# A change to a kernel

A Trainium2 kernel in Tile. Each change is traced through the code before it is run; then its result is given, and at the end why.

## The inputs

From the reference program:

~~~python
D_MODEL = 1024
BATCH = 1
SEQ = 512
DEPTH = 2
CHUNK = 64
N_META = 16
PAD_FRONT = 128 - N_META
Q_BLOCK = 128
NORM_EPS = 1e-6
NEG_INF = -1e30
A_HEADS = 8
A_DIM = 64
IDX_HEADS = 8
IDX_DIM = 64
IDX_SCALE = (IDX_DIM ** -0.5) * (IDX_HEADS ** -0.5)
TOPK_MAX = 256
B_HEADS = 4
B_DK = 64
B_DV = 128
GLA_GATE_RANK = 16
GLA_TAU = 16.0
C_HEADS = 4
C_DK = 64
C_DV = 128
ROPE_BASE = 10000.0
D_HEADS = 8
D_DIM = 64
REL_BUCKETS = 32
REL_MAX_DIST = 128
SPLIT_AB = (A_HEADS * A_DIM, A_HEADS * A_DIM, A_HEADS * A_DIM, A_HEADS * A_DIM,
            IDX_HEADS * IDX_DIM, IDX_DIM, IDX_HEADS,
            B_HEADS * B_DK, B_HEADS * B_DK, B_HEADS * B_DV, B_HEADS * B_DV, GLA_GATE_RANK)
SPLIT_CD = (C_HEADS * C_DK, C_HEADS * C_DK, C_HEADS * C_DV, C_HEADS * C_DV,
            D_HEADS * D_DIM, D_HEADS * D_DIM, D_HEADS * D_DIM, D_HEADS * D_DIM)
W_AB = sum(SPLIT_AB)
W_CD = sum(SPLIT_CD)
MIX_AB = A_HEADS * A_DIM + B_HEADS * B_DV
_drawn_inputs = setup_inputs
def setup_inputs(seed: int = 0) -> dict:
    key = jax.random.key(seed)
    ks = jax.random.split(key, 11)
    n_even = (DEPTH + 1) // 2
    n_odd = DEPTH // 2
    f32 = jnp.float32
    nrm = lambda k, shape, fan: jax.random.normal(k, shape, f32) * fan ** -0.5
    return {
        'x': jax.random.normal(ks[0], (BATCH, SEQ, D_MODEL), f32),
        'meta_tokens': jax.random.normal(ks[1], (N_META, D_MODEL), f32),
        'rel_bias': 0.1 * jax.random.normal(ks[2], (REL_BUCKETS, A_HEADS), f32),
        'norm_g': 1.0 + 0.02 * jax.random.normal(ks[3], (DEPTH, D_MODEL), f32),
        'final_g': 1.0 + 0.02 * jax.random.normal(ks[4], (D_MODEL,), f32),
        'w_in_ab': nrm(ks[5], (n_even, D_MODEL, W_AB), D_MODEL),
        'gla_gate_w2': nrm(ks[6], (n_even, GLA_GATE_RANK, B_HEADS * B_DK), GLA_GATE_RANK),
        'gla_gate_b': 0.1 * jax.random.normal(ks[7], (n_even, B_HEADS * B_DK), f32),
        'w_out_ab': nrm(ks[8], (n_even, MIX_AB, D_MODEL), MIX_AB),
        'w_in_cd': nrm(ks[9], (n_odd, D_MODEL, W_CD), D_MODEL),
        'w_out_cd': nrm(ks[10], (n_odd, MIX_CD, D_MODEL), MIX_CD),
    }
def setup_inputs(seed=0):
    import zlib
    import numpy as np
    out = dict(_drawn_inputs(seed))
    spreads = {}
    factors = {'rel_bias': 8.0, 'final_g': 2.876, 'gla_gate_b': 2.713}
    for name, (base, spread) in spreads.items():
        noise = np.random.default_rng([zlib.crc32(name.encode()), seed]).standard_normal(out[name].shape)
        drawn = base * np.exp(spread * noise) if base else spread * noise
        out[name] = __import__('jax').numpy.asarray(drawn.astype(out[name].dtype))
    for name, factor in factors.items():
        out[name] = (out[name] * factor).astype(out[name].dtype)
    return out
~~~

## The kernel

This version passes the check below. Parts that the changes do not touch are left out, as marked.

~~~python
import math
from contextlib import ExitStack
import concourse.bass as bass
import concourse.tile as tile
from concourse import mybir
from concourse.masks import make_identity
from concourse._compat import with_exitstack
F32 = mybir.dt.float32
F32R = mybir.dt.float32r
I32 = mybir.dt.int32
AF = mybir.ActivationFunctionType
ALU = mybir.AluOpType
AX = mybir.AxisListType
P = 128
DM = 1024
KT = DM // P
NMETA = 16
SEQ = 512
T = NMETA + SEQ
NB = SEQ // P
T0 = NMETA + 2 * P
EPS = 1e-6
NEG = -1e30
MARK = -3e38
TOPK = 128
IDX_SCALE = (64 ** -0.5) * (8 ** -0.5)
AQ, AK, AV, AG, IQ, IK, IW, BQ, BK, BV, BG, BA = (
    0, 512, 1024, 1536, 2048, 2560, 2624, 2632, 2888, 3144, 3656, 4168)
CQ, CK, CV, CG, DQ, DK, DV, DG = 0, 256, 512, 1024, 1536, 2048, 2560, 3072
WCOL = P
SROW = 656
G128 = [math.exp(128.0 * math.log(1.0 - 2.0 ** (-5 - h))) for h in range(4)]
def blk(b):
    return slice(NMETA + P * b, NMETA + P * (b + 1))
class Kernel:
    def __init__(self, ctx, tc, ins, out):
# ... lines 37 to 39 left out
        pool = lambda name, **k: ctx.enter_context(tc.tile_pool(name=name, bufs=1, **k))
# ... lines 41 to 54 left out
    def name(self, s):
        self.n += 1
        return f"{s}_{self.n}"
    def acc(self):
        t = self.pp.tile([P, 1024], F32, tag="acc", bufs=2, name=self.name("acc"))
        return t[:, 512 - T0:512 - T0 + T]
    def s(self):
        return self.pp.tile([P, 512], F32, tag=self.PS["s"][0], bufs=self.PS["s"][1], name=self.name("s"))
    def tr(self):
        return self.pp.tile([P, 512], F32, tag=self.PS["tr"][0], bufs=self.PS["tr"][1], name=self.name("tr"))
    def pv(self):
        return self.pp.tile([P, 512], F32, tag=self.PS["pv"][0], bufs=self.PS["pv"][1], name=self.name("pv"))
    def st(self, dt=F32):
        return self.wk.tile([P, T], dt, tag="st", bufs=self.ST, name=self.name("st"))
    def wt(self, dt=F32):
        return self.wk.tile([P, T], dt, tag="wt", bufs=self.WT, name=self.name("wt"))
    def pt(self, dt=F32):
        return self.wk.tile([P, 512], dt, tag="pt", bufs=self.PT, name=self.name("pt"))
    def vt(self, dt=F32):
        return self.wk.tile([P, 768], dt, tag="vt", bufs=8, name=self.name("vt"))
    def lt(self, dt=F32):
        return self.wk.tile([P, T], dt, tag="lt", bufs=8, name=self.name("lt"))
    def gv(self):
        return self.wk.tile([P, 512], F32, tag="gv", bufs=2, name=self.name("gv"))
    def gt(self):
        return self.wk.tile([P, T], F32, tag="gt", bufs=self.GT, name=self.name("gt"))
    def tiny(self, shape):
        return self.sm.tile(shape, F32, tag="tiny", bufs=12, name=self.name("tiny"))
    def mid(self, shape):
        return self.sm.tile(shape, F32, tag="mid", bufs=4, name=self.name("mid"))
    ST, WT, PT, GT = 10, 10, 8, 2
    RAW, WB = 5, 5
    WEVERY, WAHEAD, WPOOL = 1, 2, 4
    NL = (2, 5)
    LASTK = 4
    XL, XC, XN, XW, PW, PL = 2, 9, (0, 1, 1, 2), (1, 3, 6, 9, 12), 2, 1
    WARM = 46
    LAG = {"a": 5, "d": 6, "t": 3, "v": 5, "n": 9, "s": 6, "k": 13}
    TOPY = 3
    PS = {"s": ("x", 3), "tr": ("x", 3), "pv": ("y", 1)}
    UNITS = ((((0, 0), (1, 144)), (((0, 0, 144), (1, 0, 272)),)),
             (((2, 0),), (((2, 0, 400),),)),
             (((3, 0),), (((3, 0, 272),), ((3, 272, 528),))))
    def hi(self, out, src, scale=None):
        self.nc.scalar.activation(out, src, AF.Copy, scale=1.0 if scale is None else scale)
    def lo(self, out, src, hi, scale=None, eng=None):
        nc = self.nc
        h = hi.bitcast(F32)
        if scale is None:
            (eng or nc.vector).tensor_tensor(out, src, h, op=ALU.subtract)
        else:
            nc.vector.scalar_tensor_tensor(out, src, scale, h, op0=ALU.mult, op1=ALU.subtract)
    COMB = "ikw"
    HALVES = (slice(0, T0), slice(T0, T))
    def plan(self):
        tiles = []
        def add(src, *cols, halves=(0, 1)):
            tiles.extend((src, c, h) for c in cols for h in halves)
        add("w_in_ab", IQ, self.COMB, *(IQ + P * p for p in range(1, 4)))
        for word in self.L1.split():
            p = int(word[1:] or 0)
            if word[0] == "V":
                add("w_in_ab", *(AV + P * f for f in range(4)))
            elif word[0] == "G":
                add("w_in_ab", BQ + P * p, BK + P * p, *(c + P * h for h in (2 * p, 2 * p + 1) for c in (BV, BG)))
            elif word[0] == "A":
                add("w_in_ab", *(c + P * p for c in (AQ, AK, AG)))
        add("w_out_ab", *(P * f for f in range(KT)), halves=(1, 0))
        for word in self.L2.split():
            p = int(word[1:] or 0)
            if word[0] == "V":
                add("w_in_cd", *(DV + P * f for f in range(4)))
            elif word[0] == "R":
                add("w_in_cd", CQ + P * p, CK + P * p, *(c + P * h for h in (2 * p, 2 * p + 1) for c in (CV, CG)))
            elif word[0] == "S":
                add("w_in_cd", *(c + P * p for c in (DQ, DK, DG)))
        for n in range(2):
            add("w_out_cd", n, halves=[4, 5, 6, 7, 0, 1, 2, 3])
        return tiles
    def load(self):
        nc = self.nc
        if not self.tiles:
            return
        src, col, i = key = self.tiles.pop(0)
        raw = self.wp.tile([P, 512], F32, tag="raw", bufs=self.RAW, name=self.name("raw"))
# ... lines 140 to 142 left out
        else:
# ... lines 144 to 149 left out
            for at, lo, n in cols:
                nc.sync.dma_start(r[:, :, at:at + n], w[:, lo:lo + n].rearrange("(k p) c -> p k c", p=P))
        self.raws.append((key, raw))
    def split_next(self):
        nc = self.nc
        if not self.raws:
            return
        key, raw = self.raws.pop(0)
        wh = self.wp.tile([P, 512], F32R, tag="wh", bufs=self.WB, name=self.name("wh"))
        wl = self.wp.tile([P, 512], F32R, tag="wl", bufs=self.WB, name=self.name("wl"))
        if self.nw < self.PW:
            nc.gpsimd.tensor_scalar(wh, raw, 1.0, 1.0, op0=ALU.mult, op1=ALU.mult)
        else:
            self.hi(wh, raw)
        self.nw += 1
        pool = self.nw <= self.PL or self.nw * self.WPOOL % 8 < self.WPOOL
        self.lo(wl, raw, wh, eng=nc.gpsimd if pool else nc.vector)
        self.ready.append((key, wh, wl))
        self.load()
    def weights(self, *key):
        if not self.ready:
            self.split_next()
        k, wh, wl = self.ready.pop(0)
        assert k == key, (k, key)
        if key[0] == "w_out_cd":
            return wh, wl
        return [x.rearrange("p (k c) -> p k c", k=KT // 2) for x in (wh, wl)]
    def begin(self, src, col, xh, xl, frames=False, order=range(KT)):
# ... lines 178 to 181 left out
        if frames:
            a = self.pp.tile([P, 1024], F32, tag="acc", bufs=2, name=self.name("acc"))[:, :SEQ]
# ... lines 184 to 187 left out
        def products(ks, cols=None, tick=True):
            for k in ks:
                if ws[k // 4] is None:
                    ws[k // 4] = self.weights(src, col, k // 4)
                wh, wl = ws[k // 4]
                for i, (w, x) in enumerate(((wh, xh), (wh, xl), (wl, xh))):
                    for c in parts if cols is None else [cols]:
                        nc.tensor.matmul(a[:, c.start - c0:c.stop - c0], w[:, k % 4, :], x[:, k, c],
                                         start=k == order[0] and i == 0, stop=k == order[-1] and i == 2)
                if tick:
                    self.tick(1 if cols is None else (cols.stop - cols.start) / T)
        return a, products
    def project(self, *args, **kw):
        a, products = self.begin(*args, **kw)
        products(list(kw.get("order", range(KT))))
        return a
    def add(self, steps, wait=1, name=None):
        self.chains.append([self.now + wait, steps, name])
    def tick(self, n=1):
        self.owed += n
        while self.owed >= 1:
            self.owed -= 1
            self.now += 1
            if self.now % self.WEVERY == 0 and len(self.ready) < self.WAHEAD:
                self.split_next()
            due = [c for c in self.chains if c[0] <= self.now]
# ... lines 214 to 220 left out
    def wait(self, t):
        while self.now < t:
            yield t - self.now
    def finish(self, name=None):
        for _ in range(10000):
            if not any(name is None or c[2] == name for c in self.chains):
                return
            self.tick()
        raise AssertionError(name)
    def transpose(self, out, in_):
        n, p0 = in_.shape[0], in_.start_partition
        p0 = p0() if callable(p0) else p0
        self.nc.tensor.transpose(out, in_, self.ident[p0:p0 + n, p0:p0 + n])
    def consts(self):
        nc, ins = self.nc, self.ins
        nc.scalar.preload_act_table_set("natural_log_exp_and_others")
        self.ident = self.cp.tile([P, P], F32, name="ident")
# ... lines 238 to 241 left out
        self.one = self.cp.tile([P, 1], F32, name="one")
        nc.vector.memset(self.one, 1.0)
        self.eps = self.cp.tile([P, 1], F32, name="eps")
        nc.vector.memset(self.eps, EPS)
        self.gains = self.cp.tile([P, 18], F32, name="gains")
        self.g = self.gains[:, :16].rearrange("p (l k) -> p l k", l=2)
        self.gb = self.gains[:, 16:18]
    def late_consts(self):
        nc, ins = self.nc, self.ins
        def load(name, shape, src, dt=F32):
            t = self.cp.tile(shape, dt, name=name)
            nc.sync.dma_start(t, src, allow_slow_non_contiguous=True)
            return t
        self.ones = self.cp.tile([P, P], F32, name="ones")
        nc.gpsimd.memset(self.ones, 1.0)
        self.w2 = self.cp.tile([P, 256], F32, name="w2")
# ... lines 258 to 263 left out
        self.attm = [self.cp.tile([NMETA, NMETA], F32, name=f"attm{i}") for i in range(2)]
        for t in self.attm:
            nc.gpsimd.memset(t, 0.0)
        self.ptm = self.cp.tile([96, 512], F32R, name="ptm")
    def rstd(self, out, ms, n):
        nc = self.nc
        nc.scalar.activation(out, ms, AF.Ln, bias=self.eps[:out.shape[0], 0:1], scale=1.0 / n)
        nc.scalar.activation(out, out, AF.Exp, scale=-0.5)
    def load_x(self):
        nc, ins = self.nc, self.ins
        self.hh = self.big.tile([P, KT, T], F32R, tag="hh", name=self.name("hh"))
        self.hl = self.big.tile([P, KT, T], F32R, tag="hl", name=self.name("hl"))
# ... lines 276 to 293 left out
        def square(b):
            n = NMETA if b is None else P
            ss = self.tiny([P, 2])
            junk = self.wt()
            x0, x1 = xs[b]
            nc.scalar.activation(junk[:n, :512], x0[:n], AF.Square, accum_out=ss[:n, 0:1])
            junk = self.wt()
            nc.vector.scalar_tensor_tensor(junk[:n, :512], x1[:n], 1.0, x1[:n], op0=ALU.mult, op1=ALU.mult,
                                           accum_out=ss[:n, 1:2])
            nc.vector.tensor_tensor(ms[b][:n], ss[:n, 0:1], ss[:n, 1:2], op=ALU.add)
        def norm(b):
            n = NMETA if b is None else P
            x0, x1 = xs[b]
            r = ms[b][:n]
            self.rstd(r, r, DM)
            nc.vector.tensor_scalar(x0[:n], x0[:n], r, None, op0=ALU.mult)
            nc.gpsimd.tensor_scalar(x1[:n], x1[:n], r, 1.0, op0=ALU.mult, op1=ALU.mult)
        def turn(group, t0, k):
            tr = self.s()
            j, c = k // 4, slice(P * (k % 4), P * (k % 4 + 1))
            at = 0
            for b in group:
                n = NMETA if b is None else P
                self.transpose(tr[:, at:at + n], xs[b][j][:n, c])
                at += n
            g = self.g[:, 0, k:k + 1]
            c = slice(t0, t0 + at)
            self.hi(self.hh[:, k, c], tr[:, :at], scale=g)
            self.lo(self.hl[:, k, c], tr[:, :at], self.hh[:, k, c], scale=g)
# ... lines 323 to 349 left out
    def q_stack(self, a, scale):
        e, o = self.st(F32R), self.st(F32R)
        w = a.shape[1]
        off = T - w
        e, o = e[:, off:], o[:, off:]
        self.hi(e[0:64], a[0:64], scale)
        self.hi(o[64:128], a[64:128], scale)
        self.lo(e[64:128], a[0:64], e[0:64], scale)
        self.lo(o[0:64], a[64:128], o[64:128], scale)
        return e, o, off
    def k_stack(self, a):
        e, o, l = self.st(F32R), self.st(F32R), self.st(F32R)
        self.hi(e[0:64], a[0:64])
        self.hi(o[64:128], a[64:128])
        self.hi(e[64:128], a[0:64])
        self.hi(o[0:64], a[64:128])
        self.lo(l[0:64], a[0:64], e[0:64])
        self.lo(l[64:128], a[64:128], o[64:128])
        return e, o, l
    def qk(self, out, q, k, l, odd, qs, ks):
        nc = self.nc
        r = slice(64, 128) if odd else slice(0, 64)
        nc.tensor.matmul(out, q[:, qs], k[:, ks], start=True, stop=False)
        nc.tensor.matmul(out, q[r, qs], l[r, ks], start=False, stop=True)
    def qk_banks(self, banks, q, k, kl, odd, frames=False):
        at = 0
        for prods in banks:
            s = self.s()
            n = 0
            for b, k0, k1 in prods:
                qs = slice(P * b, P * (b + 1)) if frames else blk(b)
                self.qk(s[:, n:n + k1 - k0], q, k, kl, odd, qs, slice(k0, k1))
                n += k1 - k0
            yield s[:, :n], at, prods
            at += n
    def indexer(self, first, a):
        nc = self.nc
        w = "w_in_ab"
        e, o, _ = self.q_stack(first, 1.0)
        self.ba = self.lt()
        nc.vector.tensor_copy(self.ba[64:128], a[64:128])
        ik, ikl = self.st(F32R), self.st(F32R)
        self.hi(ik[0:64], a[0:64])
        self.hi(ik[64:128], a[0:64])
        self.lo(ikl[0:64], a[0:64], ik[0:64])
        self.lo(ikl[64:128], a[0:64], ik[0:64])
        self.iw = self.big.tile([P, NB, 8], F32, tag="iw", name="iw")
        self.score = [self.lt() for _ in range(NB)]
        self.add(self.index_weights(), self.LAG["v"])
        self.add(self.index_steps(0, (e, o), ik, ikl), self.LAG["s"])
        for p in range(1, 4):
            e, o, _ = self.q_stack(self.project(w, IQ + P * p, self.hh, self.hl, frames=True), 1.0)
            self.add(self.index_steps(p, (e, o), ik, ikl), self.LAG["s"], f"i{p}")
    def index_weights(self):
        tr = self.tr()
        for b in range(NB):
            self.transpose(tr[:, 64 * b:64 * b + 64], self.ba[64:128, blk(b)])
        self.nc.vector.tensor_copy(self.iw, tr[:, :256].rearrange("p (b c) -> p b c", b=NB)[:, :, 0:8])
        yield 1
# ... lines 409 to 429 left out
    def topk(self):
# ... lines 431 to 434 left out
        for r in range(TOPK // 8):
            for b in range(NB):
                nk = NMETA + P * (b + 1)
                sc = self.score[b][:, :nk]
                m8 = self.sm.tile([P, 8], F32, tag="m8", bufs=4, name=self.name("m8"))
# ... lines 440 to 448 left out
    def bias_steps(self):
        nc, ins = self.nc, self.ins
        rb = self.cp.tile([32, 8], F32, name="rb")
        nc.sync.dma_start(rb, ins["rel_bias"])
        oh = self.wt()
        oh2 = self.wt()
        nc.sync.dma_start(oh[:32, :512], ins["c_bucket"][:, :512])
        nc.sync.dma_start(oh2[:32, :SROW - 512], ins["c_bucket"][:, 512:])
        self.reps = []
        yield 8
        s1, s2 = self.s(), self.s()
        nc.tensor.matmul(s1[:8, :512], rb, oh[:32, :512], start=True, stop=True)
        nc.tensor.matmul(s2[:8, :SROW - 512], rb, oh2[:32, :SROW - 512], start=True, stop=True)
        r = self.wt()
        r2 = self.wt()
        nc.vector.tensor_copy(r[:8, :512], s1[:8, :512])
        nc.vector.tensor_copy(r2[:8, :SROW - 512], s2[:8, :SROW - 512])
        self.rows = self.dp.tile([8, SROW], F32, name="rows")
        nc.sync.dma_start(self.rows[:, :512], r[:8, :512])
        nc.sync.dma_start(self.rows[:, 512:], r2[:8, :SROW - 512])
        for h in range(8):
            t = self.dp.tile([P, SROW], F32, name=f"rep{h}")
            row = self.rows[h:h + 1, :]
            nc.sync.dma_start(t, bass.AP(tensor=row.tensor, offset=row.offset, ap=[[0, P], [1, SROW]]))
            self.reps.append(t)
        yield 1
    def strip(self, h):
        t = self.lt()
        row = self.reps[h][0:1, :]
        src = bass.AP(tensor=row.tensor, offset=row.offset + P - 1, ap=[[SROW - 1, P], [1, T]])
        self.nc.sync.dma_start(t, src)
        return t
    def values(self, src, col):
        nc = self.nc
        vh = [self.vt(F32R) for _ in range(NB)]
        vl = [self.vt(F32R) for _ in range(NB)]
        vm = self.wk.tile([96, 512], F32R, tag="vm", bufs=1, name=self.name("vm"))
        for t in vh + vl:
            nc.gpsimd.memset(t.rearrange("p (f c) -> p f c", f=4)[:, :, 64:128].bitcast(F32), 0.0)
        early = []
        if self.second:
            for f in range(2):
                a, products = self.begin(src, col + P * f, self.hh, self.hl)
                products(range(4), self.HALVES[0])
                if f == 0:
                    self.second()
                products(range(4, KT), self.HALVES[0])
                early.append((a, products))
            self.second = None
        for f in range(4):
            if f < len(early):
                a, products = early[f]
                products(range(KT), self.HALVES[1])
            else:
                a = self.project(src, col + P * f, self.hh, self.hl)
            v = self.wt()
            nc.scalar.copy(v, a)
            self.add(self.value_steps(f, v, vh, vl, vm), self.LAG["v"], f"v{f}")
        return vh, vl, vm
    def value_steps(self, f, v, vh, vl, vm):
# ... lines 509 to 514 left out
        for b in range(NB):
            self.transpose(t[:, P * b:P * (b + 1)], v[:, blk(b)])
        heads = lambda x: x[:, 192 * f:192 * f + 192].rearrange("p (o c) -> p o c", c=64)[:, 0:3:2, :]
        for b in range(NB):
            tb = t[:, P * b:P * (b + 1)].rearrange("p (o c) -> p o c", o=2)
# ... lines 520 to 529 left out
    def vcols(self, t, p, odd):
        return t[:, 192 * p + 64 * odd:192 * p + 64 * odd + P]
    def weights_meta(self, pm, g):
        t = self.tr()
        n = 2 * P
        for i in range(2):
            self.transpose(t[:32, P * i:P * (i + 1)], pm[:, 2 * g + i].rearrange("p o c -> p (o c)"))
        c = slice(n * g, n * (g + 1))
        self.hi(self.ptm[0:32, c], t[:32, :n])
        self.hi(self.ptm[64:96, c], t[:32, :n])
        self.lo(self.ptm[32:64, c], t[:32, :n], self.ptm[0:32, c])
    TILES = ((((0, 0, 2), (1, 1, 1)),), (((0, 2, 2), (1, 2, 2)), ((2, 2, 2), (3, 3, 1))))
    def weights_turned(self, w, bank):
# ... lines 543 to 553 left out
        for j, b0, nb in bank:
            parts.append((j, b0, nb, ph[:, at:at + P * nb], pl[:, at:at + P * nb]))
            at += P * nb
        return parts
    def weighted(self, o, parts, v, p, odd, first, last):
        nc = self.nc
        vh, vl, vm = v
        if first is not None:
            c = slice(2 * P * first, 2 * P * (first + 1))
            nc.tensor.matmul(o[:, c], vm[:, P * p:P * (p + 1)], self.ptm[:, c], start=True, stop=False)
        for i, (j, b0, nb, ph, pl) in enumerate(parts):
            dst = o[:, P * b0:P * (b0 + nb)]
            xh, xl = self.vcols(vh[j], p, odd), self.vcols(vl[j], p, odd)
            nc.tensor.matmul(dst, xh, ph, start=False, stop=False)
            nc.tensor.matmul(dst, xh, pl, start=False, stop=False)
            nc.tensor.matmul(dst, xl, ph, start=False, stop=last and i == len(parts) - 1)
    def pair(self, scores, pm, v, p, gates, tmp, lag, meta=None):
        ws, turned, at = {}, {}, {}
        o = None
        for word in self.PAIR.split():
            odd, u = int(word[1]), int(word[2])
            if word[0] == "S":
                yield from scores(odd, u, ws)
                at[odd, min(u, 1)] = self.now + lag
            elif word[0] == "M":
                yield from self.wait(max(at[0, u], at[1, u]))
                self.weights_meta(pm, u)
                yield 1
            elif word[0] == "T":
                yield from self.wait(at[odd, u])
                turned[odd, u] = []
                for bank in self.TILES[u]:
                    turned[odd, u] += self.weights_turned({b: ws[odd, b] for b in (2 * u, 2 * u + 1)}, bank)
                    at[odd, u] = self.now + self.LAG["t"]
                    yield 1
                for b in (2 * u, 2 * u + 1):
                    del ws[odd, b]
            elif word[0] == "P":
                yield from self.wait(at[odd, u])
                if o is None:
                    o = self.pv()
                self.weighted(o, turned.pop((odd, u)), v, p, odd, u if odd == 0 else None, odd == 1)
                yield 1
            elif word[0] == "L" and meta:
                yield from meta(odd)
        while not gates:
            yield 1
        self.nc.vector.tensor_tensor(tmp[:, NMETA:], o, gates[0][:, NMETA:], op=ALU.mult)
        if meta:
            yield from meta(2)
    PAIR = "S00 S10 S01 S11 S02 M00 T00 T10 S12 P00 P10 L00 M01 T01 L10 T11 P01 P11"
    def new_mix(self):
        self.mx = self.big.tile([P, KT, T], F32, tag="mx", name=self.name("mx"))
    def split_mix(self, ks, frames=False):
        c = slice(NMETA, T) if frames else slice(0, T)
        for f in ks:
            self.hi(self.mh[:, f, c], self.mx[:, f, c])
            self.lo(self.ml[:, f, c], self.mx[:, f, c], self.mh[:, f, c])
    def new_parts(self):
        return [self.big.tile([P, KT, T], F32R, tag=t, name=self.name(t)) for t in ("hh", "hl")]
    def gate(self, src, col, frames=False):
        nc = self.nc
        a = self.project(src, col, self.hh, self.hl, frames=frames)
        c = slice(T - a.shape[1], T)
        t, e = self.gt(), self.wt()
        nc.scalar.activation(e[:, c], a, AF.Exp, scale=-1.0)
        nc.scalar.copy(t[:, c], a)
        nc.scalar.activation(e[:, c], e[:, c], AF.Ln, bias=self.one[:, 0:1])
        nc.scalar.activation(e[:, c], e[:, c], AF.Exp, scale=-1.0)
        nc.gpsimd.tensor_tensor(t[:, c], t[:, c], e[:, c], op=ALU.mult)
        return t
    def values_a(self):
        self.va = self.values("w_in_ab", AV)
    def attention_a(self, p):
        w = "w_in_ab"
        strips = [self.strip(2 * p + odd) for odd in range(2)]
        qe, qo, _ = self.q_stack(self.project(w, AQ + P * p, self.hh, self.hl), 0.125)
        ke, ko, kl = self.k_stack(self.project(w, AK + P * p, self.hh, self.hl))
        gates = []
        if p > 1:
            self.finish(f"a{p - 2}")
        self.add(self.attention_steps(p, (qe, qo), (ke, ko), kl, strips, gates), self.LAG["s"], f"a{p}")
        gates.append(self.gate(w, AG + P * p))
    def attention_steps(self, p, qs, ks, kl, strips, gates):
        nc = self.nc
        v = self.va
        tmp = self.mx[:, p]
        lm = self.tiny([NMETA, 2, NMETA])
        pm = self.pmt()
        def scores(odd, u, ws):
            blocks, banks = self.UNITS[u]
            q, k, strip = qs[odd], ks[odd], strips[odd]
# ... lines 646 to 683 left out
        def meta(step):
            if step == 0:
                m2 = self.tiny([NMETA, 2])
                nc.vector.tensor_reduce(m2, lm, axis=AX.X, op=ALU.max)
                nc.vector.tensor_tensor(lm, lm, m2.unsqueeze(2).broadcast_to([NMETA, 2, NMETA]), op=ALU.subtract)
                nc.scalar.activation(lm, lm, AF.Exp)
                nc.vector.tensor_reduce(m2, lm, axis=AX.X, op=ALU.add)
                nc.vector.reciprocal(m2, m2)
                nc.vector.tensor_tensor(lm, lm, m2.unsqueeze(2).broadcast_to([NMETA, 2, NMETA]), op=ALU.mult)
            elif step == 1:
                t = self.tr()
                self.transpose(t[:32, :NMETA], lm.rearrange("p o c -> p (o c)"))
                pmm = self.sm.tile([96, NMETA], F32R, tag="pmm", bufs=2, name=self.name("pmm"))
                self.hi(pmm[0:32], t[:32, :NMETA])
                self.hi(pmm[64:96], t[:32, :NMETA])
                self.lo(pmm[32:64], t[:32, :NMETA], pmm[0:32])
                mm.append(pmm)
            else:
                t = self.tr()
                nc.tensor.matmul(t[:, :NMETA], v[2][:, P * p:P * (p + 1)], mm[0], start=True, stop=True)
                nc.vector.tensor_tensor(tmp[:, :NMETA], t[:, :NMETA], gates[0][:, :NMETA], op=ALU.mult)
            yield 1
        yield from self.pair(scores, pm, v, p, gates, tmp, self.LAG["a"], meta)
    def pmt(self):
        return self.sm.tile([P, NB, 2, NMETA], F32, tag="pm", bufs=2, name=self.name("pm"))
    def head_values(self, v):
        t = self.tr()
        for b in range(NB):
            self.transpose(t[:, P * b:P * (b + 1)], v[:, blk(b)])
        vt = self.gv()
        self.nc.scalar.copy(vt, t)
        t = self.tr()
        self.transpose(t[:NMETA, :P], v[:, :NMETA])
        vm = self.sm.tile([NMETA, P], F32, tag="vm", bufs=2, name=self.name("vm"))
        self.nc.scalar.copy(vm, t[:NMETA, :P])
        return vt, vm
    def heads(self, p, w, cv, cg, steps, name, frames):
        for h in range(2):
            head = 2 * p + h
            v = self.wt()
            self.nc.scalar.copy(v, self.project(w, cv + P * head, self.hh, self.hl))
            gates = []
            if head > 1:
                self.finish(f"{name}{head - 2}")
            self.add(steps(head, slice(64 * h, 64 * h + 64), v, gates), self.LAG["v"], f"{name}{head}")
            gates.append(self.gate(w, cg + P * head, frames=frames))
    def head_norm(self, src, n, center):
        nc = self.nc
        c = src.shape[1]
        bc = lambda x: x[:n, :c].unsqueeze(2).broadcast_to([n, c, P])
        out = self.wt()
        ov = out[:n, :c * P].rearrange("p (c e) -> p c e", c=c)
# ... lines 736 to 748 left out
        return out
    def gla(self, p):
        nc = self.nc
        w = "w_in_ab"
        a = self.acc()
        for c in (slice(0, T0), slice(T0, T)):
# ... lines 755 to 777 left out
        def stack(dst, a, h, e, scale):
            r = slice(64 * h, 64 * h + 64)
            v4 = lambda x, i: x[:, NMETA:].rearrange("p (b i c) -> p b i c", b=NB, i=2)[:, :, i, :]
            nc.gpsimd.memset(dst, 0.0)
            nc.vector.scalar_tensor_tensor(dst[0:64, :NMETA], a[r, :NMETA], scale, e[r, :NMETA],
                                           op0=ALU.mult, op1=ALU.mult)
            for i in range(2):
                nc.vector.scalar_tensor_tensor(v4(dst[64 * i:64 * i + 64], i), v4(a[r], i), scale, v4(e[r], i),
                                               op0=ALU.mult, op1=ALU.mult)
# ... lines 787 to 796 left out
        self.heads(p, w, BV, BG, lambda head, r, v, gates: self.gla_steps(
            head, r, v, gates, ep, qs[head % 2], ks[head % 2], kh[head % 2]), "g", False)
    def gla_steps(self, head, r, v, gates, ep, qs, ks, kh):
        nc = self.nc
        att = self.wt()[:, :512].rearrange("p (b c) -> p b c", b=NB)
# ... lines 802 to 834 left out
        for b in range(NB):
# ... lines 836 to 839 left out
            if b < NB - 1:
                c2 = slice(P * (b + 1), P * (b + 2))
                nc.vector.scalar_tensor_tensor(ss[0:64, c2], ss[64:128, c], ep[r, e0 + 64:e0 + 65],
                                               s[64:128, c], op0=ALU.mult, op1=ALU.add)
        yield self.LAG["s"]
        o = self.pv()
        ov = o.rearrange("p (b e) -> p b e", b=NB)
# ... lines 847 to 850 left out
        on = self.head_norm(ov, P, False)
        yield self.LAG["n"]
        while not gates:
            yield 1
        self.finish_head(4 + head, on, om, gates[0])
        yield 1
    def finish_head(self, f, on, om, gate):
        nc = self.nc
        t = self.tr()
        for b in range(NB):
            self.transpose(t[:, P * b:P * (b + 1)], on[:, P * b:P * (b + 1)])
        tmp = self.mx[:, f]
        nc.vector.tensor_tensor(tmp[:, NMETA:], t, gate[:, NMETA:], op=ALU.mult)
        if om is not None:
            t = self.tr()
            self.transpose(t[:, :NMETA], om[:NMETA, :P])
            nc.vector.tensor_tensor(tmp[:, :NMETA], t[:, :NMETA], gate[:, :NMETA], op=ALU.mult)
    def residual(self, f, r):
        nc, ins = self.nc, self.ins
# ... lines 870 to 883 left out
    def out_ab(self):
        nc, ins = self.nc, self.ins
        w = "w_out_ab"
        order = [4, 5, 6, 7, 0, 1, 2, 3]
        self.finish("a2")
        self.mh, self.ml = self.new_parts()
        self.split_mix(order[:-1])
# ... lines 891 to 893 left out
        halves = self.HALVES
        begin = lambda f: self.begin(w, P * f, self.mh, self.ml, order=order)
        def residual(f):
            self.add(self.residual(f, rx[f]), name=f"x{f}")
        def finish(f, a, cols):
            self.finish(f"x{f}")
            nc.vector.tensor_tensor(self.h[f][:, cols], a[:, cols], rx[f][:, cols], op=ALU.add)
            q = sq if f == 0 else rx[f]
            nc.scalar.activation(q[:, cols], self.h[f][:, cols], AF.Square)
            if 0 < f < KT - 2:
                nc.gpsimd.tensor_tensor(sq[:, cols], sq[:, cols], q[:, cols], op=ALU.add)
        two = []
        for f in range(2):
            residual(f)
            two.append(begin(f))
            two[f][1](order[:-1])
        self.finish("a3")
        self.split_mix(order[-1:])
        for f in range(2):
            two[f][1](order[-1:])
            finish(f, two[f][0], slice(0, T))
        residual(2)
        for f in range(2, KT - 2):
            residual(f + 1)
            a, products = begin(f)
            products(order)
            finish(f, a, slice(0, T))
        residual(KT - 1)
        self.finish()
        rs = self.st()
        two = {f: begin(f) for f in (KT - 2, KT - 1)}
        def norm(i):
            c = halves[i]
            n = self.s()[:, :c.stop - c.start]
            for j, x in enumerate((sq, rx[KT - 2], rx[KT - 1])):
                nc.tensor.matmul(n, self.ones, x[:, c], start=j == 0, stop=j == 2)
            self.rstd(rs[:, c], n, DM)
            for k in range(KT):
                t = self.wt()
                nc.vector.scalar_tensor_tensor(t[:, c], self.h[k][:, c], self.g[:, 1, k:k + 1], rs[:, c],
                                               op0=ALU.mult, op1=ALU.mult)
                self.hi(self.mh[:, k, c], t[:, c])
                self.lo(self.ml[:, k, c], t[:, c], self.mh[:, k, c], eng=nc.gpsimd if k in self.NL else nc.vector)
        for i, c in enumerate(halves):
            for f, (a, products) in two.items():
# ... lines 939 to 941 left out
                products(order[4:], c)
                finish(f, a, c)
        self.hh, self.hl = self.mh, self.ml
        self.res = [[self.dp.tile([P, 512], F32, name=f"res{b}{n}") for n in range(2)] for b in range(NB)]
        self.add(self.residual_out())
        self.second = lambda: norm(1)
    def residual_out(self):
        nc = self.nc
        for n in range(2):
            for b in range(NB):
                t = self.tr()
                for j in range(4):
                    self.transpose(t[:, P * j:P * (j + 1)], self.h[4 * n + j][:, blk(b)])
                r = self.wt()
                nc.scalar.copy(r[:, :512], t)
                nc.sync.dma_start(self.res[b][n], r[:, :512])
                yield 0 if b % 2 == 0 else 1
# ... lines 959 to 972 left out
    def tables(self):
        nc, ins = self.nc, self.ins
        self.cos, self.sin = self.lt(), self.lt()
        nc.sync.dma_start(self.cos, ins["c_cos"])
        nc.sync.dma_start(self.sin, ins["c_sin"])
    def retention(self, p):
        nc, ins = self.nc, self.ins
        w = "w_in_cd"
        q = self.rotary(self.project(w, CQ + P * p, self.hh, self.hl, frames=True), 1.0)
        k = self.rotary(self.project(w, CK + P * p, self.hh, self.hl), 0.125)
        qx = self.st()
        nc.vector.tensor_tensor(qx[:, :512].rearrange("p (b c) -> p b c", b=NB),
                                q.rearrange("p (b c) -> p b c", b=NB),
                                self.xi[:, p:p + 1, :].broadcast_to([P, NB, P]), op=ALU.mult)
        kz, kzm = self.wt(), self.mid([NMETA, P])
        self.add(self.key_steps(p, k, kz, kzm), self.LAG["k"])
        self.heads(p, w, CV, CG, lambda head, r, v, gates: self.retention_steps(
            head, r, v, gates, q, k, qx, kz, kzm), "r", True)
    def key_steps(self, p, k, kz, kzm):
        nc = self.nc
        t = self.tr()
        for b in range(NB):
            self.transpose(t[:, P * b:P * (b + 1)], k[:, blk(b)])
        for h in range(2):
            tv = t.rearrange("p (b h c) -> p b h c", b=NB, h=2)[:, :, h, :]
            kv = kz[:, :512].rearrange("p (b h c) -> p b h c", b=NB, h=2)[:, :, h, :]
            nc.scalar.activation(kv, tv, AF.Copy, scale=self.zeta[:, 0, 2 * p + h:2 * p + h + 1])
        t = self.tr()
        self.transpose(t[:NMETA, :P], k[:, :NMETA])
        for h in range(2):
            nc.scalar.activation(kzm[:, 64 * h:64 * h + 64], t[:NMETA, 64 * h:64 * h + 64], AF.Copy,
                                 scale=self.zeta[:NMETA, 1, 2 * p + h:2 * p + h + 1])
        yield 1
    def retention_steps(self, head, r, v, gates, q, k, qx, kz, kzm):
        nc = self.nc
        vt, vm = self.head_values(v)
        yield 1
        h = head % 2
        d = r
        s = self.s()
        sv = s.rearrange("p (b c) -> p b c", b=NB)
        for b in range(NB):
            nc.tensor.matmul(sv[:, b], k[r, blk(b)], q[r, P * b:P * (b + 1)], start=True, stop=True)
        att = self.wt()
        av = att[:, :512].rearrange("p (b c) -> p b c", b=NB)
        nc.vector.tensor_tensor(av, sv, self.dmat[:, head:head + 1, :].broadcast_to([P, NB, P]), op=ALU.mult)
        yield 1
        s = self.s()
        nc.tensor.matmul(s[:64, 384:512], kzm[:, d], vm, start=True, stop=True)
        for b in range(NB - 1):
            nc.tensor.matmul(s[:64, P * b:P * (b + 1)], kz[:, P * b + 64 * h:P * b + 64 * h + 64],
                             vt[:, P * b:P * (b + 1)], start=True, stop=True)
        ss = self.st()
        nc.vector.tensor_copy(ss[r, 0:P], s[:64, 384:512])
        for b in range(NB - 1):
            nc.vector.scalar_tensor_tensor(ss[r, P * (b + 1):P * (b + 2)], ss[r, P * b:P * (b + 1)],
                                           G128[head], s[:64, P * b:P * (b + 1)], op0=ALU.mult, op1=ALU.add)
        yield self.LAG["s"]
        o = self.pv()
        ov = o.rearrange("p (b e) -> p b e", b=NB)
        for b in range(NB):
            c = slice(P * b, P * (b + 1))
            nc.tensor.matmul(ov[:, b], av[:, b], vt[:, c], start=True, stop=False)
            nc.tensor.matmul(ov[:, b], qx[r, c], ss[r, c], start=False, stop=True)
        on = self.head_norm(ov, P, True)
        yield self.LAG["n"]
        while not gates:
            yield 1
        self.finish_head(head, on, None, gates[0])
        yield 1
    def values_d(self):
        self.vd = self.values("w_in_cd", DV)
    def stick(self, p):
        w = "w_in_cd"
        qe, qo, _ = self.q_stack(self.project(w, DQ + P * p, self.hh, self.hl, frames=True), 0.125)
        ke, ko, kl = self.k_stack(self.project(w, DK + P * p, self.hh, self.hl))
        gates = []
        if p > 1:
            self.finish(f"d{p - 2}")
        self.add(self.stick_steps(p, (qe, qo), (ke, ko), kl, gates), self.LAG["s"], f"d{p}")
        gates.append(self.gate(w, DG + P * p, frames=True))
    def stick_steps(self, p, qs, ks, kl, gates):
        nc = self.nc
        pm = self.pmt()
        def scores(odd, u, ws):
# ... lines 1058 to 1084 left out
            yield 1
        yield from self.pair(scores, pm, self.vd, p, gates, self.mx[:, 4 + p], self.LAG["d"])
    def out_cd(self):
        nc, ins = self.nc, self.ins
        order = [4, 5, 6, 7, 0, 1, 2, 3]
        self.finish("r2")
        self.finish("d3")
        self.mh, self.ml = self.new_parts()
        self.split_mix(order[:-1], True)
# ... lines 1094 to 1096 left out
        ss = self.cp.tile([P, NB, 2], F32, name="ss")
        ys = {}
        for n in range(2):
            rs = []
            for b in range(NB):
                r = self.wt()[:, :512]
                nc.sync.dma_start(r, self.res[b][n])
                rs.append(r)
            if n == 0:
                accs = [self.pp.tile([P, 1024], F32, tag="acc", bufs=2, name=self.name("acc")) for _ in range(2)]
# ... lines 1107 to 1110 left out
            def products(b, k):
                if k not in ws:
                    ws[k] = self.weights("w_out_cd", n, k)
                wh, wl = ws[k]
                for i, (m, x) in enumerate(((self.mh, wh), (self.mh, wl), (self.ml, wh))):
                    nc.tensor.matmul(o[b], m[:, k, blk(b)], x, start=k == order[0] and i == 0,
                                     stop=k == order[-1] and i == 2)
            def sums(b):
                y, junk = ys[b, n], self.pt()
                nc.vector.tensor_tensor(y, o[b], rs[b], op=ALU.add)
                nc.scalar.activation(junk, y, AF.Square, accum_out=ss[:, b, n:n + 1])
            last = KT - self.LASTK if n else KT
            for k in order[:last]:
                if n == 0 and k == order[-1]:
                    self.finish()
                    self.split_mix([k], True)
                for b in range(NB):
# ... lines 1128 to 1139 left out
                r = self.tiny([P, 1])
                nc.scalar.activation(r, ss[:, b, 1:2], AF.Ln, bias=ss[:, b, 0:1], scale=1.0 / DM)
                nc.scalar.activation(r, r, AF.Exp, scale=-0.5)
                y = ys[b, 1]
                nc.vector.scalar_tensor_tensor(y, y, r, gf[1], op0=ALU.mult, op1=ALU.mult)
                nc.sync.dma_start(self.out[0, P * b:P * (b + 1), 512:], y)
                y = ys[b, 0]
                nc.scalar.activation(y, y, AF.Copy, scale=r)
                nc.sync.dma_start(self.out[0, P * b:P * (b + 1), :512], y)
    L1, L2 = "V G0 G1 D A0 A1 A2 A3", "V S0 S1 R0 S2 S3 R1"
    def play(self, parts, run):
        for p in parts.split():
            run[p[0]](*(int(x) for x in p[1:]))
    def run(self):
        nc = self.nc
        self.consts()
        with self.tc.manual_schedule(engines={e.engine for e in (nc.tensor, nc.vector, nc.scalar, nc.gpsimd)}):
            a, b = self.load_x()
        self.late_consts()
        self.add(self.bias_steps())
        self.indexer(a, b)
        self.new_mix()
        run = {"G": self.gla, "V": self.values_a, "D": lambda: self.finish("topk"), "A": self.attention_a}
        self.play(self.L1, run)
        self.out_ab()
        self.new_mix()
        self.tables()
        run = {"V": self.values_d, "S": self.stick, "R": self.retention}
        self.play(self.L2, run)
        self.out_cd()
@with_exitstack
def hybrid_trunk_kernel(ctx: ExitStack, tc: tile.TileContext, ins, out):
    Kernel(ctx, tc, ins, out).run()
def _constants():
    import numpy as np
# ... lines 1175 to 1193 left out
    c["c_cos"] = np.ascontiguousarray(np.tile(cos, (4, 1)))
# ... lines 1195 to 1205 left out
_INS = ["x", "meta_tokens", "rel_bias", "norm_g", "final_g", "w_in_ab", "gla_gate_w2", "gla_gate_b",
        "w_out_ab", "w_in_cd", "w_out_cd"]
def kernel(**inputs):
# ... lines 1209 to 1216 left out
    for name, a in {**given, **_constants()}.items():
        arrays[f"in_{name}_dram"] = a
        aps[name] = nc.dram_tensor(f"in_{name}_dram", a.shape, _mybir.dt.from_np(a.dtype), kind="ExternalInput").ap()
    out = nc.dram_tensor("out_0_dram", (1, SEQ, DM), F32, kind="ExternalOutput").ap()
# ... lines 1221 to 1225 left out
~~~

## The check

Each version is built for the chip and then run in the instruction-level simulator with its race detector on. The run must end, and the outputs must be finite and agree with the reference within bounds. A version can fail by a data race, a semaphore race, a deadlock, NaN or inf, wrong values, a read of memory that it has not written, or a refusal by the build. The simulator fills memory that was never written with NaN and refuses most reads of bytes that still belong to an earlier tile. Tile gives a tile its slot at its first write; tiles of one tag take their slots in the order in which the code first writes them, while other ready work may be reordered; a deadlock over slots is found when the kernel is built. The race detector takes semaphore waits and drains, with what follows from them, as order. Queue order serves between TensorE's matmuls and transposes, except in the row-tile case below; on another engine it does not order a compute instruction's write after an earlier compute instruction's read, whatever the distance. It also counts as data races, when nothing orders them, two engines on one PSUM bank and 32-partition quadrant, reads included; two matmuls from different row tiles of one tiling mode into one bank and quadrant; and two Pool instructions in which different Q7 cores both read or both write the same 16 partitions, the cores being counted from each operand's start partition. A wait on an engine's compute instruction covers its earlier compute instructions. Most reads of SBUF or PSUM bytes last written under another tensor's name are refused, padding included.

## Change 1, to the kernel above

~~~diff
--- before.py
+++ after.py
@@ -84,12 +84,12 @@
         return self.sm.tile(shape, F32, tag="mid", bufs=4, name=self.name("mid"))
     ST, WT, PT, GT = 10, 10, 8, 2
     RAW, WB = 5, 5
-    WEVERY, WAHEAD, WPOOL = 1, 2, 4
+    WEVERY, WAHEAD, WPOOL = 1, 2, 3
     NL = (2, 5)
     LASTK = 4
-    XL, XC, XN, XW, PW, PL = 2, 9, (0, 1, 1, 2), (1, 3, 6, 9, 12), 2, 1
+    XL, XC, XN, XW, PW, PL = 2, 9, (0, 1, 1, 2), (1, 4, 7, 10, 13), 2, 1
     WARM = 46
-    LAG = {"a": 5, "d": 6, "t": 3, "v": 5, "n": 9, "s": 6, "k": 13}
+    LAG = {"a": 5, "d": 6, "t": 1, "v": 4, "n": 9, "s": 6, "k": 17}
     TOPY = 3
     PS = {"s": ("x", 3), "tr": ("x", 3), "pv": ("y", 1)}
     UNITS = ((((0, 0), (1, 144)), (((0, 0, 144), (1, 0, 272)),)),
@@ -118,7 +118,9 @@
             elif word[0] == "G":
                 add("w_in_ab", BQ + P * p, BK + P * p, *(c + P * h for h in (2 * p, 2 * p + 1) for c in (BV, BG)))
             elif word[0] == "A":
-                add("w_in_ab", *(c + P * p for c in (AQ, AK, AG)))
+                add("w_in_ab", AQ + P * p, AK + P * p)
+            elif word[0] == "C":
+                add("w_in_ab", AG + P * p)
         add("w_out_ab", *(P * f for f in range(KT)), halves=(1, 0))
         for word in self.L2.split():
             p = int(word[1:] or 0)
@@ -601,7 +603,7 @@
         self.nc.vector.tensor_tensor(tmp[:, NMETA:], o, gates[0][:, NMETA:], op=ALU.mult)
         if meta:
             yield from meta(2)
-    PAIR = "S00 S10 S01 S11 S02 M00 T00 T10 S12 P00 P10 L00 M01 T01 L10 T11 P01 P11"
+    PAIR = "S00 S10 S01 S11 S02 M00 T00 T10 S12 P00 P10 M01 T01 L00 T11 L10 P01 P11"
     def new_mix(self):
         self.mx = self.big.tile([P, KT, T], F32, tag="mx", name=self.name("mx"))
     def split_mix(self, ks, frames=False):
@@ -624,6 +626,7 @@
         return t
     def values_a(self):
         self.va = self.values("w_in_ab", AV)
+        self.gates_a = {}
     def attention_a(self, p):
         w = "w_in_ab"
         strips = [self.strip(2 * p + odd) for odd in range(2)]
@@ -633,7 +636,9 @@
         if p > 1:
             self.finish(f"a{p - 2}")
         self.add(self.attention_steps(p, (qe, qo), (ke, ko), kl, strips, gates), self.LAG["s"], f"a{p}")
-        gates.append(self.gate(w, AG + P * p))
+        self.gates_a[p] = gates
+    def gate_a(self, p):
+        self.gates_a[p].append(self.gate("w_in_ab", AG + P * p))
     def attention_steps(self, p, qs, ks, kl, strips, gates):
         nc = self.nc
         v = self.va
@@ -1146,7 +1151,7 @@
                 y = ys[b, 0]
                 nc.scalar.activation(y, y, AF.Copy, scale=r)
                 nc.sync.dma_start(self.out[0, P * b:P * (b + 1), :512], y)
-    L1, L2 = "V G0 G1 D A0 A1 A2 A3", "V S0 S1 R0 S2 S3 R1"
+    L1, L2 = "V G0 G1 D A0 A1 C0 C1 A2 A3 C2 C3", "V S0 S1 R0 S2 S3 R1"
     def play(self, parts, run):
         for p in parts.split():
             run[p[0]](*(int(x) for x in p[1:]))
@@ -1159,7 +1164,8 @@
         self.add(self.bias_steps())
         self.indexer(a, b)
         self.new_mix()
-        run = {"G": self.gla, "V": self.values_a, "D": lambda: self.finish("topk"), "A": self.attention_a}
+        run = {"G": self.gla, "V": self.values_a, "D": lambda: self.finish("topk"), "A": self.attention_a,
+               "C": self.gate_a}
         self.play(self.L1, run)
         self.out_ab()
         self.new_mix()
~~~

### Trace

1. The hunks, in order.
 - `WPOOL` 4→3 changes which `wl` splits go to Pool. `XW` becomes (1, 4, 7, 10, 13). `LAG` t goes 3→1, v 5→4, k 13→17.
 - `plan` makes "A" take AQ, AK and a new "C" take AG.
 - `PAIR` moves L00 and L10 behind M01 T01 and T11.
 - `values_a` creates `gates_a`, `attention_a` stores its list there, and `gate_a` appends to it (tags gt, wt, acc).
 - `L1` becomes "... A0 A1 C0 C1 A2 A3 C2 C3", and `run` gets "C".

2. `WPOOL`: `pool = self.nw <= self.PL or self.nw * self.WPOOL % 8 < self.WPOOL`. Three of eight splits go to Pool instead of four. The operands `wl`, `raw`, `wh` are all SBUF, so a Pool subtract is legal. Closed. `XW` is read only in the left-out part of load_x, so it stays open.

3. Does the weight order match its use? The plan gives AQ0 AK0 AQ1 AK1 AG0 AG1 AQ2 AK2 AQ3 AK3 AG2 AG3, each in halves 0, 1. The calls are A0 (AQ0, AK0), A1 (AQ1, AK1), C0, C1, A2, A3, C2, C3. The assertion `assert k == key, (k, key)` is met at every pop. "V" runs first, so `gates_a` exists.

4. Can a finish wait for a gate that never comes? A2 calls `self.finish("a0")`, and C0 has appended by then. A3 finishes a1 after C1. `out_ab` finishes a2 and a3 after C2 and C3. None of them loops to 10000. The gt order is still g0..g3, a0..a3. The third A gate (C2) follows `finish("a0")` and the fourth follows `finish("a1")`, so two slots suffice for the A gates.

5. PAIR. T01 needs `ws[0, 2]` and `ws[0, 3]`, written by S01 and S02. T11 needs S11 and S12. M01 waits on at[0,1] and at[1,1]. P01 and P11 find `turned` filled. L00 (softmax of `lm`) still precedes L10, which transposes it, and meta(2) comes last. The order is consistent. With t=1 the P words merely come earlier in the code.

6. `ptm` is one shared tile. Chain a1 is now added 16 ticks after a0 (A1's q and k projections), where it was 24. Could a1's M00 fall between a0's M00 and P00? That interval is T00, T10, S12, a few steps, and both chains have the same shape. An overlap is not visible from the printed lines. The live counts of pt and wt while a0 and a1 overlap more depend on scores and weights_turned, which are partly left out. They stay open.

7. `pv` has one slot ("y", 1). a0's `o` is read only after `while not gates`. C0's projection ends 24 ticks after a0 was added. a1 begins at 16 + 6 = 22 and must pass five S words plus M00, T00, T10 and S12 before P00. The read of a0's `o` therefore comes into the code before a1's P00, if chains advance when due.

8. LAG v. `values` adds each value_steps after 4 ticks; its `v` was copied before the add. For `gla` and `retention`, `v` is likewise written before the add. `index_weights` reads `ba`, also written before its add. Nothing is lost there.

9. LAG k. `retention` has `kz, kzm = self.wt(), self.mid([NMETA, P])`, then `self.add(self.key_steps(p, k, kz, kzm), self.LAG["k"])`. The only writers of these two are the `nc.scalar.activation(kv, ...)` and `nc.scalar.activation(kzm...)` in key_steps. The readers are in retention_steps: `nc.tensor.matmul(s[:64, 384:512], kzm[:, d], vm, ...)` and the following matmuls on `kz`. Do the writes still come first in the code?
 Let N be `now` at the add. key_steps is due at N + 17.
 `heads` for h=0 first runs `self.project(w, cv + P * head, ...)`. That is `products(list(range(8)))` with `cols` None, so 8 calls of `self.tick(1)`, giving N + 8. Head 0 does not finish anything. The steps are added with LAG v = 4, due at N + 12.

10. By hand for head 0:
 - N+12: `head_values`, yield 1.
 - N+13: the `sv` matmuls and `av`, yield 1.
 - N+14: the matmul reads `kzm[:, d]`, then three read `kz`.
 - N+17: key_steps writes them.
 The gate projection after the add supplies ticks N+9 to N+16, so N+14 is reached inside it.
 With the old constants: key at N+13, head at N+8+5 = N+13. key_steps was added earlier and due no later, so the writes preceded the read. The new values turn that order round, to a margin of −3.

11. Could something hold back the r chain? tick is partly left out: `due = [c for c in self.chains if c[0] <= self.now]` is printed, the stepping of it is not. If it steps only some of the due chains, a still-running d1 could delay r0 by three ticks. `wait` yields `t - self.now`, so a yielded number reads as a tick count; this supports the count in step 10. For R1 (head 2), `finish("r0")` comes before the add and ticks only if r0 is still alive. r0 should be gone by then, so the same gap would recur.

12. What does the read meet? Tile records dependencies in code order. The read of `kzm` has no earlier writer, so no wait leads from key_steps to it; the later write is ordered behind the read if anything. `kzm` has no written bytes under its name at the read, and neither has `kz`. The bytes are unwritten or those of an earlier tile of tags mid and wt, a refused read. The slot is given only at the first write, so a build-time stop is also conceivable.

13. Weighing. The gate split, plan and PAIR hold in the printed lines. Slot pressure in the a0/a1 overlap is possible but unseen. The strongest fault is the order of `kzm`/`kz`: reads at N+14, writes at N+17, on every schedule if due chains all step. The forecast is a read of memory not yet written. The remaining doubt is the hidden part of tick.

Verdict before the run: it reads memory that it has not written, or goes out of bounds (chance of passing: 30 in 100).

### Result

The version read memory that it had not written, or went out of bounds.

~~~text
RuntimeError: Attempt to read data for sbuf tensor mid_1205_6369 (id: 919) accessed memory that's potentially conflicting with
  - mid_907_4701 (line 84, id: 692)
~~~

## Trying a fix

Steps 9 to 12 found this fault. `mid_1205_6369`, allocated at line 84 in `mid`, is very likely the `kzm` read before `key_steps` writes it, its bytes still under `mid_907_4701`. The repair makes `key_steps` due no later than head 0's steps: 8 + 4 = 12 ticks.

~~~diff
--- before.py
+++ after.py
@@ -90,5 +90,5 @@
     XL, XC, XN, XW, PW, PL = 2, 9, (0, 1, 1, 2), (1, 4, 7, 10, 13), 2, 1
     WARM = 46
-    LAG = {"a": 5, "d": 6, "t": 1, "v": 4, "n": 9, "s": 6, "k": 17}
+    LAG = {"a": 5, "d": 6, "t": 1, "v": 4, "n": 9, "s": 6, "k": 12}
     TOPY = 3
     PS = {"s": ("x", 3), "tr": ("x", 3), "pv": ("y", 1)}
~~~

`key_steps` is added first and becomes due at N+12 with head 0, the same relation as the 13 and 8+5 of the passing kernel. The writes of `kzm` and `kz` then precede the reads in the code, for R1 too. The failing version was built without a deadlock, but moving the key step earlier shifts the turns of the three x slots and the first write of `kz`. A slot stop or a later hidden fault remains possible, though less likely than a pass. Chance of passing: 84 in 100.

The patched version passed the check.

The run confirms the cause: with `key_steps` added first and due at N+12 with head 0, the refused read is gone; the patched version was not run on a chip. The patch cures the fault by putting the writes first in the code. It gives up the change's lag of 17 for k. The order still rests on tick counts and on which chain is added first; a flag from `key_steps` to the readers in `retention_steps` would hold it at any lag.

## Why change 1 failed

The rule comes from the code and the stated check: a read must follow its write in the order in which the code emits them, since a matmul emitted first has no earlier writer to wait for. In the passing kernel `key_steps` was added first and was due no later than head 0's steps, both at N+13; this protected these reads, and no flag did. A chip would be harmed: by the code, the matmuls would multiply leftover bytes, and the keys would arrive too late (not run).

The trace in hindsight. The forecast was right, by the right cause. Steps 9 and 10 decided it. By the same count, lag 17 alone would fail too (read at N+15 with v at 5, not run); v at 4 costs one tick more. Step 12 left open whether the build would stop first; it did not. Step 11's doubt about the left-out part of `tick` is settled as far as the outcome: nothing held the reader back enough. The patched version puts the writes first again, keeps the gate split, `XW`, `PAIR` and the other lags, and passes, so the doubts of steps 2, 6 and 7 did not bring a fault there. Steps 6, 10 and 11 rested partly on left-out lines, and so did the tick counts of the fix, since the stepping in `tick` is not printed.

To carry over. When a change alters a lag in a kernel whose producer and consumer chains are ordered only by tick counts and by which chain is added first, compute the tick of the first read and of its write, and look for a flag that ties them; without one, these are all that keep the write first.
